# A change to a kernel

A Trainium2 kernel in raw Bass. Each change is traced through the code before it is run; then its result is given, and at the end why.

## The inputs

From the reference program:

~~~python
D_MODEL = 1024
BATCH = 1
SEQ = 256
DEPTH = 2
N_MIXERS = 2
PLE_DIM = 256
FFN_HIDDEN = ((8 * D_MODEL // 3 + 255) // 256) * 256
DA_HEADS = 8
DA_HEAD_DIM = D_MODEL // (2 * DA_HEADS)
Q_BLOCK = 128
NA_HEADS = 16
NA_HEAD_DIM = D_MODEL // NA_HEADS
GRID_W = 64
NA_KR = 8
NA_KC = 16
NORM_EPS = 1e-6
SUBLN_EPS = 1e-5
N_EVEN = (DEPTH + 1) // 2
N_ODD = DEPTH // 2
HEAD_DIM = 64
CONV_W = 3
A_W = D_MODEL // 2
B_W = D_MODEL - A_W
POOL_WINDOWS = (2, 4, 8, 16)
N_POOL = len(POOL_WINDOWS)
POOL_G = B_W // N_POOL
EV_IN_W = 3 * A_W + B_W
MIX_W = A_W + B_W
H_FOX = D_MODEL // (2 * HEAD_DIM)
H_MOBA = D_MODEL // (2 * HEAD_DIM)
H_ATT = H_FOX + H_MOBA
ATT_W = H_ATT * HEAD_DIM
OD_IN_W = 3 * ATT_W + H_FOX
ATTN_SCALE = HEAD_DIM ** -0.5
FOX_Q_BLOCK = 128
MOBA_BLOCK = 256
MOBA_TOPK = 3
MOBA_Q_CHUNK = 32
T5_BUCKETS = 32
T5_MAX_DIST = 128
FORGET_BIAS_INIT = 2.0
D_FF = 2816
RMS_EPS = 1e-6
_drawn_inputs = setup_inputs
def setup_inputs(seed=0):
    out = dict(first_inputs(seed))
    for name, value in second_inputs(seed + 1).items():
        if name != "x":
            out[name + "_2"] = value
    return out
def setup_inputs(seed=0):
    import zlib
    import numpy as np
    out = dict(_drawn_inputs(seed))
    spreads = {}
    factors = {'norm_ple': 5.121,
     'da_lambda_k1': 8.0,
     'da_lambda_q2': 8.0,
     'na_b_qkv': 3.552,
     'ffn_conv_b_2': 7.629}
    for name, (base, spread) in spreads.items():
        noise = np.random.default_rng([zlib.crc32(name.encode()), seed]).standard_normal(out[name].shape)
        drawn = base * np.exp(spread * noise) if base else spread * noise
        out[name] = jnp.asarray(drawn.astype(out[name].dtype))
    for name, factor in factors.items():
        out[name] = (out[name] * factor).astype(out[name].dtype)
    return out
~~~

## The kernel

This version passes the check below. Parts that the changes do not touch are left out, as marked.

~~~python
from contextlib import ExitStack
import numpy as np
import concourse.bass as bass
from concourse import mybir
F32 = mybir.dt.float32
F32R = mybir.dt.float32r
ALU = mybir.AluOpType
ACT = mybir.ActivationFunctionType
X = mybir.AxisListType.X
P = 128
D = 1024
S = 256
KT = D // P
TT = S // P
FFN = 2816
FT = FFN // P
HEADS = 16
PAIRS = HEADS // 2
DH = 64
GRID_W = 64
LAM_INIT = 0.2
MASKED = -1e30
RPB_ROW = GRID_W
RPB_HEAD = 15 * RPB_ROW
RPB_LEAD = 512
RPB_SIZE = 2 * RPB_LEAD + HEADS * RPB_HEAD
RING = 3
CHUNK = KT * 256
NORM_EPS = 1e-6
SUBLN_EPS = 1e-5
COL_BQK, COL_EVCONV, COL_PSCALE = 0, 16, 28
COL_CONV = (32, 32 + 3 * FT)
COL_CONVB = (32 + 6 * FT, 32 + 7 * FT)
COL_SUBLN = 32 + 8 * FT
COL_BF = COL_SUBLN + 1
NCOLS = COL_BF + 1
C_ID, C_COLM, C_CAUS, C_SEL, NCONST = 0, 128, 192, 576, 592
F_W = 64
def make_plan():
    plan = []
    for layer in (0, 1):
# ... lines 42 to 52 left out
PLAN, START, NCHUNKS = make_plan()
KIND = {name: kind for name, kind, _ in PLAN}
COUNT = {name: n for name, _, n in PLAN}
D_TILES = (8, 8, 6)
def last(name):
    return START[name] + COUNT[name] - 1
def width(c):
    for name, kind, n in PLAN:
        if START[name] <= c < START[name] + n:
            if name == "f3":
                return KT * F_W
            return 256 * D_TILES[(c - START[name]) % 3] if kind == "D" else CHUNK
FOURS = [name for name, _, _ in PLAN if name[:2] in ("wo", "v0", "v1", "v3") or name == "evout"]
FOURTH = {name: 3 * n for n, name in enumerate(FOURS)}
NORMS = ("mix0", "ffn0", "ple0", "mix1", "ffn1", "ple1", "mix2", "ffn2", "mix3", "ffn3", "final")
NORM = {name: n for n, name in enumerate(NORMS)}
MID = NORM["mix2"]
GAM = {name: 8 * n for n, name in enumerate(
    ("mix0", "ffn0", "ple0", "mix1", "ffn1", "ple1", "fin1", "mix2", "ffn2", "mix3", "ffn3",
     "final"))}
XBUF = {"mix0": 0, "ffn0": 1, "ple0": 1, "mix1": 0, "ffn1": 1, "ple1": 1, "mix2": 0, "ffn2": 0,
        "mix3": 0, "ffn3": 1, "final": 1}
def sums_of(n):
    return 2 if n == MID else 1
def sq_base(n):
    return 4 * n + (4 if n > MID else 0)
def add_base(n):
    return 3 * n + (3 if n > MID else 0)
UNITS = 2 * PAIRS
SC_BASE = (0, UNITS, 2 * UNITS)
TR_BASE = (0, PAIRS, PAIRS + UNITS)
PV_BASE = (0, PAIRS, 2 * PAIRS)
STEPS = 2 * (8 + 4)
MIX_BASE = {"wo0": 0, "wo1": 8, "evout": 16, "wo3": 19}
ATTENTIONS = (("qk0", "wo0", "v0"), ("qk1", "wo1", "v1"), ("qk3", "wo3", "v3"))
O_BUF, N_BUF = 0, 1
COPY_BASE = {"qk0": 0, "qk1": 8, "ev": 16, "qk3": 24}
SS = 4
SUM_AT = {"v0": (2, 0), "v1": (2, 0), "v3": (1, 1)}
SPREAD_AT = {"v0": (3, 0), "v1": (2, 1), "v3": (2, 1)}
V_BANKS = (1, 2, 3, 5)
QK_BANKS = (0, 1, 2)
WO_BANKS = (0, 1, 2, 3)
PROJ_BANKS = (2, 3, 5, 6)
GATE_BANKS = (7, 0, 1, 7)
EV_BANKS = (2, 3, 5)
EVOUT_BANKS = (0, 1, 6, 7)
F3_BANK = 6
FFN_BANKS = (((5, 6), (0, 1), (2, 3)), ((5, 6), (0, 1), (2, 3)), (2, 3, 5), (5, 6, 7))
DOWN_BANKS = ((0, 2, 5, 0), (0, 2, 5, 0), (0, 6, 0, 6), (0, 2, 0, 2))
def mixer_kernel(nc, w, cols, consts, evconst, out):
    with ExitStack() as ctx:
        def sb(name, shape, dt=F32, c=ctx):
            return c.enter_context(nc.sbuf_tensor(name, shape, dt))
        def sem(name):
            return ctx.enter_context(nc.semaphore(name))
        raw = sb("raw", [P, RING, CHUNK])
        whi = sb("whi", [P, RING, CHUNK], F32R)
        wlo = sb("wlo", [P, RING, CHUNK], F32R)
        h = sb("h", [P, KT, S])
        with ExitStack() as c:
            xs = [sb(f"x{i}", [P, KT, 2, S], F32R, c) for i in range(2)]
        with ExitStack() as c:
            spare = [sb(f"spare{i}", [P, KT, 2, S], F32, c) for i in range(2)]
        ctx.enter_context(nc.sbuf_tensor("x_region", [P, 2 * KT * 2 * S], F32))
        with ExitStack() as c:
            nab = sb("nab", [P, HEADS, 6 * GRID_W], F32, c)
        with ExitStack() as c:
            t5b = sb("t5b", [P, 8, 384], F32, c)
            t5row = sb("t5row", [8, 384], F32, c)
            onehot = sb("onehot", [32, 384], F32, c)
            fmov = sb("fmov", [P, 8, S], F32, c)
            relb = sb("relb", [32, 8], F32, c)
        with ExitStack() as c:
# ... lines 127 to 129 left out
        ctx.enter_context(nc.sbuf_tensor("bias_region", [P, HEADS * 6 * GRID_W], F32))
        with ExitStack() as c:
            hid = sb("hid", [P, FT, 2, S], F32R, c)
            gu = sb("gu", [P, RING, 2, S], F32, c)
            acc = sb("acc", [P, RING, S], F32, c)
        with ExitStack() as c:
# ... lines 136 to 149 left out
        ctx.enter_context(nc.sbuf_tensor("mix_region", [P, region], F32))
        sq = sb("sq", [P, 2, 2 * S])
        ssum = sb("ssum", [P, 2, 2 * S])
        rst = sb("rst", [P, S])
# ... lines 154 to 165 left out
        ps = ctx.enter_context(nc.psum_tensor("ps", [P, 8, 512], F32))
# ... lines 167 to 173 left out
        w_used = sem("w_used")
# ... lines 175 to 210 left out
        part_ok = sem("part_ok")
        sum_ok = sem("sum_ok")
        gu_ok = sem("gu_ok")
# ... lines 214 to 217 left out
        mul_ok = sem("mul_ok")
# ... lines 219 to 248 left out
        d_step = sem("d_step")
        g_step = sem("g_step")
        t5_rows = nc.dram_tensor("t5_rows", [8 * 384], F32, kind="Internal").ap()
        t5_dram = nc.dram_tensor("t5_scratch", [P, 8 * 384], F32, kind="Internal").ap()
# ... lines 253 to 255 left out
        def pcol(i):
            return col[:, i:i + 1]
        def gamma(name, k):
            if name == "mix2":
                return gmid[:, 0, k:k + 1]
            return gcol[:, GAM[name] + k:GAM[name] + k + 1]
        def bank(b):
            return ps[:, b, :]
        def hpair(p):
            return h[:, 2 * p:2 * p + 2, :].rearrange("p k t -> p (k t)")
        def over2(r):
            return r.unsqueeze(1).to_broadcast([P, 2, S])
        def slot8(t, c, n=256):
            return t[:, c % RING, 0:KT * n].rearrange("p (k n) -> p k n", k=KT)
        def slot2(t, c):
            return t[:, c % RING, :].rearrange("p (k n) -> p k n", k=2)
        def other(name):
            return xs[1 - XBUF[name]]
        def scaled_pair(p):
            return probT[:, p % 2, :].rearrange("p (k t) -> p k t", k=2)
        def p_parts(layer):
            b = other(f"ple{layer}")
            return spare[1 - XBUF[f"ple{layer}"]][:, 2, :, :], b[:, 0:2, 0, :], b[:, 0:2, 1, :]
        def chunk_sources(name, i):
            W = w[name]
# ... lines 281 to 298 left out
        def chunk_slots(name, i):
            c = START[name] + i
            if KIND[name] in "TG":
                return [slot2(raw, c)[:, a:a + 1, :] for a in range(2)]
            s8 = slot8(raw, c, F_W if name == "f3" else 256)
            n = D_TILES[i % 3] if KIND[name] == "D" else KT
            return [s8[:, 0:n // 2, :], s8[:, n // 2:n, :]]
        EV_ORDER = (6, 7, 2, 3, 4, 5, 0, 1)
        EVOUT_ORDER = (2, 3, 0, 1)
        def qk_tile(i):
            return 8 * (i % 2) + 2 * (i // 2)
        def earlier(turn, jj, n):
            if isinstance(turn, int) and RING * turn + jj < n:
                return None
            return (turn, jj - n) if jj >= n else (turn - 1, jj - n + RING)
        def ffn_chunks(engine, body):
            for jj in range(RING):
                body(0, jj)
            with engine.Fori(1, FT // RING) as turn:
                for jj in range(RING):
                    body(turn, jj)
            body(FT // RING, 0)
        def hg_pair(p):
            return spare[1][:, 2 * p:2 * p + 2, 0, :]
        def y_pair(p):
            return spare[1][:, 2 * p:2 * p + 2, 1, :]
        def gu_gate(i):
            return gu[:, i % RING, :, :].rearrange("p a b -> p (a b)")
        block = ctx.enter_context(nc.Block())
        @block.sync
        def _(sp):
            sp.dma_start(gcol[:], w["gammas"]).then_inc(gcol_in, 16)
            def load_x(p):
                sp.dma_start(h[:, 2 * p:2 * p + 2, :],
                             w["x"][2 * p * P:(2 * p + 2) * P, :].rearrange("(k p) t -> p k t", p=P)
                             ).then_inc(x0_in[p], 16)
            def load_chunk(name, i):
                src, dst = chunk_sources(name, i), chunk_slots(name, i)
                c = START[name] + i
                for a in range(2):
                    sp.dma_start(dst[a], src[a]).then_inc(w_in[c % RING] if c else w0_in[a], 16)
# ... lines 340 to 346 left out
            def ffn_chunk(name):
                c0 = START[name]
                def load(turn, jj):
                    j = RING * turn + jj
                    sp.wait_ge(w_lo, c0 - RING + 1 + j)
                    for a in range(2):
                        src = w[name][a][:, bass.ds(P * j, P)].rearrange("(k p) n -> p k n", p=P)
                        sp.dma_start(slot8(raw, c0 + jj)[:, :, P * a:P * (a + 1)], src
                                     ).then_inc(w_in[(c0 + jj) % RING], 16)
                return load
            for name, kind, n in PLAN:
# ... lines 358 to 371 left out
        def _(gp):
            steps = [0]
            def link(ins):
                steps[0] += 1
                ins.then_inc(g_step, 1)
                gp.wait_ge(g_step, steps[0])
# ... lines 378 to 382 left out
            def add_squares(name):
                n = NORM[name]
                per = sums_of(n)
                for p in range(1, 4):
                    for s in range(per):
# ... lines 388 to 406 left out
                        nc.gpsimd.tensor_tensor(total[:, 0:S], total[:, 0:S], more[:, S:2 * S],
                                                ALU.add).then_inc(add_ok, 1)
            def rstd(name):
                n = NORM[name]
# ... lines 411 to 423 left out
            def load_p(layer):
                gp.dma_start(p_parts(layer)[0],
                             w["p"][layer].rearrange("(k p) t -> p k t", p=P)).then_inc(p_in, 16)
# ... lines 427 to 430 left out
            nc.gpsimd.tensor_scalar(gmid[:, 1, :], gcol[:, GAM["fin1"]:GAM["fin1"] + KT],
                                    D ** -0.5, None, ALU.mult).then_inc(gmid_ok, 1)
            rstd("mix0")
            gp.wait_ge(const_in, 32)
# ... lines 435 to 438 left out
            def load_neighbourhood(h0):
                rpb = w["rpb"]
                for r in range(2):
                    src = bass.AP(tensor=rpb.tensor, offset=RPB_LEAD + RPB_HEAD * h0 + RPB_ROW * (5 - r) + 15,
                                  ap=[[RPB_SIZE - 1, GRID_W], [RPB_HEAD, 2], [1, 6 * GRID_W]])
                    gp.dma_start(nab[GRID_W * r:GRID_W * (r + 1), h0:h0 + 2, :], src
                                 ).then_inc(nab_in, 16)
            for layer in range(2):
# ... lines 447 to 458 left out
                if layer == 0:
                    for piece in range(HEADS // 2):
                        gp.wait_ge(w_used, START["ffn0"] + 4 + 2 * piece)
                        load_neighbourhood(2 * piece)
                    gp.wait_ge(nab_in, 16 * HEADS)
                    gp.wait_ge(w_used, START["down0"])
                    mask = colmask.unsqueeze(1).to_broadcast([P, 6, GRID_W])
                    for head in range(HEADS):
# ... lines 467 to 501 left out
            gp.wait_ge(t5_back, 32)
            gp.wait_ge(w_used, START["down2"])
            for head in range(8):
                ins = nc.gpsimd.tensor_tensor(t5b[:, head, :], t5b[:, head, :], causal, ALU.add)
# ... lines 506 to 514 left out
        def _(ac):
            steps = [0]
            def link(ins):
                steps[0] += 1
                ins.then_inc(a_step, 1)
                ac.wait_ge(a_step, steps[0])
            def split(c, turn=0):
                if c >= NCHUNKS:
                    return
                ac.wait_ge(w_in[c % RING], 32 * (c // RING + (c % RING > 0)) + 32 * turn)
                if c >= RING:
                    ac.wait_ge(w_used, c - RING + 1 + RING * turn)
                n = width(c)
                nc.scalar.copy(whi[:, c % RING, 0:n], raw[:, c % RING, 0:n]).then_inc(w_hi, 1)
            def split_first(a):
                ac.wait_ge(w0_in[a], 16)
                cs = slice(a * D, (a + 1) * D)
                nc.scalar.copy(whi[:, 0, cs], raw[:, 0, cs]).then_inc(w_hi if a else w0_hi, 1)
            def splits(name, skip=0):
                for i in range(COUNT[name] - skip):
                    split(START[name] + i + RING)
            def split_p(layer):
                praw, phi, _ = p_parts(layer)
                ac.wait_ge(p_in, 16 * (layer + 1))
                nc.scalar.copy(phi, praw).then_inc(p_hi, 1)
            def h_ready(name, p):
                n = NORM[name]
                if n:
                    ac.wait_ge(h_ok, 4 * (n - 1) + p + 1)
                else:
                    ac.wait_ge(x0_in[p], 16)
            def take_x(name, p):
                h_ready(name, p)
                for k in range(2 * p, 2 * p + 2):
                    nc.scalar.activation(xs[XBUF[name]][:, k, 0, :], h[:, k, :], ACT.Copy,
                                         scale=gamma(name, k)).then_inc(x_hi, 1)
# ... lines 551 to 571 left out
            def pair(name, p):
                take_x(name, p)
                squares(name, p)
            def scaled_hi(a):
                for p in range(4):
                    ac.wait_ge(xn_ok, 4 * a + p + 1)
                    nc.scalar.copy(xs[N_BUF][:, 2 * p:2 * p + 2, 0, :], scaled_pair(p)
                                   ).then_inc(xn_hi, 1)
            def copy_out(name, i):
                c = START[name] + i
                src = bank(QK_BANKS[i % RING])
                ac.wait_ge(w_used, c + 1)
                if name == "qk1":
                    if i == 0:
# ... lines 586 to 596 left out
            def attention(a):
# ... lines 598 to 600 left out
                def exps(u):
                    ac.wait_ge(max_ok, base + u + 1)
                    for t in range(TT):
                        off, n = span(a, t)
                        ins = nc.scalar.activation(prob[:, u % 4, off:off + n],
                                                   prob[:, u % 4, off:off + n], ACT.Exp,
                                                   bias=nmax[:, u, t:t + 1],
                                                   accum_out=sums[:, u, t:t + 1])
                    ins.then_inc(exp_ok, 1)
                def take_T(u):
                    k = TR_BASE[a] + u
                    ac.wait_ge(prob_tr, k + 1)
                    if k >= 2:
                        ac.wait_ge(pv_out, k - 1 if a == 0 else PV_BASE[a] + u // 2)
                    n = 512 if a < 2 else 384
                    nc.scalar.copy(probT[:, k % 2, 0:n], bank(6)[:, 0:n]).then_inc(probT_ok, 1)
                def square_o(j):
                    ac.wait_ge(pv_out, j + 1)
                    for t in range(TT):
                        ins = nc.scalar.activation(osq[:, t, :], bank(7)[:, t * P:(t + 1) * P],
                                                   ACT.Square, accum_out=ostat[:, 0, j, t:t + 1])
                    ins.then_inc(o_sq, 1)
                def take_o(j):
                    if a == 0:
                        if j == 0:
                            ac.wait_ge(cst_ok, 1)
                        ac.wait_ge(o_tr, j + 1)
                        nc.scalar.activation(ob[:, j, 0, :], bank(7)[:, S:2 * S], ACT.Copy,
                                             scale=pcol(COL_SUBLN)).then_inc(mix_hi, 1)
                    else:
                        ac.wait_ge(pv_out, PV_BASE[a] + j + 1)
                        nc.scalar.copy(ob[:, j, 0, :], bank(7)[:, 0:S]).then_inc(mix_hi, 1)
                for s in range(STEPS):
                    j = (s - 4) // 2
# ... lines 635 to 656 left out
                    if s == STEPS - 2:
                        split(START[qk] + s // 2 - 1 + RING)
            def ffn(layer):
                name = f"ffn{layer}"
                conv = layer >= 2
                c0, base = START[name], FT * layer
                def value(jj):
                    return acc[:, jj:jj + 1, :] if conv else gu[:, jj:jj + 1, 0, :]
                def hi(turn, jj):
                    j = RING * turn + jj
                    ac.wait_ge(mul_ok, base + 1 + j)
                    nc.scalar.copy(hid[:, bass.ds(j, 1), 0, :], value(jj)).then_inc(hid_hi, 1)
                def silu(turn, jj):
                    j = RING * turn + jj
                    if conv:
                        ac.wait_ge(conv_ok, FT * (layer - 2) + 1 + j)
                        at = acc[:, jj, :]
                    else:
                        ac.wait_ge(gu_ok, base + 1 + j)
                        at = gu[:, jj, 0, :]
                    nc.scalar.activation(at, at, ACT.Silu).then_inc(silu_ok, 1)
                def chunk(turn, jj):
                    j = RING * turn + jj
                    one, two, three = (earlier(turn, jj, n) for n in (1, 2, 3))
                    if conv:
                        split(c0 + jj + RING, turn)
                        ac.wait_ge(gu_ok, base + 1 + j)
                        if three:
                            ac.wait_ge(hid_lo, base + 1 + three[1] + RING * three[0])
                        tap = col[:, bass.ds(COL_CONV[layer - 2] + 2 + 3 * j, 1)]
                        nc.scalar.activation(acc[:, jj, :], gu[:, jj, 0, :], ACT.Identity,
                                             bias=col[:, bass.ds(COL_CONVB[layer - 2] + j, 1)],
                                             scale=tap).then_inc(conv_a, 1)
                        if one:
                            silu(*one)
                        if two:
                            hi(*two)
                        return
                    b0 = FFN_BANKS[layer][jj][0]
                    ac.wait_ge(w_used, c0 + 1 + j)
                    if three:
                        ac.wait_ge(hid_lo, base + 1 + three[1] + RING * three[0])
                    nc.scalar.copy(gu[:, jj, :, :], ps[:, b0:b0 + 2, S:2 * S]
                                   ).then_inc(part_ok, 1)
                    split(c0 + jj + RING, turn)
                    silu(turn, jj)
                    if one:
                        hi(*one)
                ffn_chunks(ac, chunk)
                if conv:
                    silu(FT // RING, 0)
                    hi(FT // RING - 1, RING - 1)
                hi(FT // RING, 0)
            def down(layer, name):
                for i in range(12):
                    if i % 3 == 2:
                        if name == "final" and i == 11:
                            h_ready(name, 3)
                            squares(name, 3)
                            final_scale(3)
                        elif name == "final":
                            h_ready(name, i // 3)
                            squares(name, i // 3)
                            final_scale(i // 3)
                        else:
                            pair(name, i // 3)
                    split(START[f"down{layer}"] + i + RING)
            def final_scale(p):
                for f in range(2):
                    ins = nc.scalar.activation(hg_pair(p)[:, f, :], h[:, 2 * p + f, :], ACT.Copy,
                                               scale=gamma("final", 2 * p + f))
                ins.then_inc(hg_ok, 1)
# ... lines 729 to 773 left out
            def pool_hi(g0):
                ac.wait_ge(pool_out, g0 + 2)
                for g in range(g0, g0 + 2):
                    ins = nc.scalar.activation(eb[:, 4 + g, 0, :], bank(EVOUT_BANKS[g])[:, 0:S],
                                               ACT.Copy, scale=pcol(COL_PSCALE + g))
                ins.then_inc(mix_hi, 1)
# ... lines 780 to 784 left out
            ac.wait_ge(ya_ok, 1)
            nc.scalar.copy(eb[:, 0:4, 0, :], ya[:]).then_inc(mix_hi, 1)
            splits("evout", 2)
            for p in range(4):
# ... lines 789 to 798 left out
            cf = START["f3"]
            ac.wait_ge(w_used, cf + 1)
            link(nc.scalar.activation(osb_f(prob)[0], bank(F3_BANK)[:, 0:S], ACT.Abs,
                                      bias=pcol(COL_BF)))
# ... lines 803 to 813 left out
        def _(ve):
            steps = [0]
            def link(ins):
                steps[0] += 1
                ins.then_inc(d_step, 1)
                ve.wait_ge(d_step, steps[0])
            def split(c, turn=0):
                if c >= NCHUNKS:
                    return
                ve.wait_ge(w_hi, c + 1 + RING * turn)
                n = width(c)
                nc.vector.tensor_tensor(wlo[:, c % RING, 0:n], raw[:, c % RING, 0:n],
                                        whi[:, c % RING, 0:n].bitcast(F32), ALU.subtract
                                        ).then_inc(w_lo, 1)
            def split_first(a):
                ve.wait_ge(w_hi if a else w0_hi, 1)
                cs = slice(a * D, (a + 1) * D)
                nc.vector.tensor_tensor(wlo[:, 0, cs], raw[:, 0, cs], whi[:, 0, cs].bitcast(F32),
                                        ALU.subtract).then_inc(w_lo if a else w0_lo, 1)
            def splits(name, skip=0):
                for i in range(COUNT[name] - skip):
                    split(START[name] + i + RING)
            def split_p(layer):
                praw, phi, plo = p_parts(layer)
                ve.wait_ge(p_hi, layer + 1)
                nc.vector.tensor_tensor(plo, praw, phi.bitcast(F32), ALU.subtract
                                        ).then_inc(p_lo, 1)
            def lo_x(name, p):
                n, x = NORM[name], xs[XBUF[name]]
                for k in range(2 * p, 2 * p + 2):
                    ve.wait_ge(x_hi, 8 * n + k + 1)
                    nc.vector.scalar_tensor_tensor(
                        out=x[:, k, 1, :], in0=h[:, k, :], scalar=gamma(name, k),
                        in1=x[:, k, 0, :].bitcast(F32), op0=ALU.mult, op1=ALU.subtract
                        ).then_inc(x_lo, 1)
            def means(name):
                n, ss = NORM[name], bank(SS)
                ve.wait_ge(ss_out, n + 1)
                if n == MID:
                    nc.vector.tensor_copy(tiny[:, 10:12], ss[:, 2:4])
                nc.vector.tensor_scalar(tiny[:, 8:10], ss[:, 0:2], NORM_EPS, None, ALU.add
                                        ).then_inc(mean_ok, 1)
            def diagonals(name):
                n = NORM[name]
                ve.wait_ge(pow_ok, n + 1)
                for s in range(sums_of(n)):
                    r = tiny[:, 12:14] if s else tiny[:, 6:8]
                    ins = nc.vector.tensor_tensor(
                        sq[:, s, 0:S].rearrange("p (t q) -> p t q", t=TT),
                        ident.unsqueeze(1).to_broadcast([P, TT, P]),
                        r.unsqueeze(2).to_broadcast([P, TT, P]), ALU.mult)
                ins.then_inc(diag_ok, 1)
            def take_r(name):
                ve.wait_ge(r_out, NORM[name] + 1)
                link(nc.vector.tensor_copy(rst[:], bank(SS)[:, S:2 * S]))
            def rstd(name):
                means(name)
                diagonals(name)
                take_r(name)
            def update(wname, banks, name, p):
                if p < 3:
                    ve.wait_ge(part_out, FOURTH[wname] + p + 1)
                else:
                    ve.wait_ge(w_used, last(wname) + 1)
                nc.vector.tensor_tensor(hpair(p), bank(banks[p]), hpair(p), ALU.add
                                        ).then_inc(h_ok, 1)
            def take_v(a):
                name = ATTENTIONS[a][2]
                for t in range(TT):
                    for n in range(2):
# ... lines 884 to 886 left out
                        else:
                            ve.wait_ge(w_used, last(name) + 1)
                        to, src = v[:, t, n * 512:(n + 1) * 512], bank(V_BANKS[i])
                        if a == 1:
# ... lines 891 to 898 left out
            def updates(wname, banks, name):
                update(wname, banks, name, 0)
                for p in range(4):
                    if p < 3:
                        update(wname, banks, name, p + 1)
                    lo_x(name, p)
                split(last(wname) - 1 + RING)
                split(last(wname) + RING)
            def copy_out(i):
                ve.wait_ge(w_used, START["ev"] + i + 1)
                e = EV_ORDER[i]
                if e < 6:
                    dst = z[:, 2 * e:2 * e + 2, :]
                else:
                    dst = pool[:, 0, 2 * e - 12:2 * e - 10, 16:16 + S]
                src = bank(EV_BANKS[i % 3]).rearrange("p (f t) -> p f t", f=2)
                nc.vector.tensor_tensor(dst, src, over2(rst[:]), ALU.mult).then_inc(copied, 1)
            def scaled(a, p):
                name = ("mix0", "mix1", "mix3")[a]
                if p >= 2:
                    ve.wait_ge(xn_lo, 4 * a + p - 1)
                for f in range(2):
                    k = 2 * p + f
                    ins = nc.vector.scalar_tensor_tensor(
                        out=scaled_pair(p)[:, f, :], in0=h[:, k, :], scalar=gamma(name, k),
                        in1=rst[:], op0=ALU.mult, op1=ALU.mult)
                ins.then_inc(xn_ok, 1)
            def scaled_lo(a, p):
                x = xs[N_BUF][:, 2 * p:2 * p + 2, :, :]
                ve.wait_ge(xn_hi, 4 * a + p + 1)
                nc.vector.tensor_tensor(x[:, :, 1, :], scaled_pair(p), x[:, :, 0, :].bitcast(F32),
                                        ALU.subtract).then_inc(xn_lo, 1)
# ... lines 931 to 951 left out
            def attention(a):
# ... lines 953 to 955 left out
                def bias_max(u):
                    ve.wait_ge(sc_out, base + u + 1)
                    if a == 0:
                        if u >= 4:
# ... lines 960 to 991 left out
                def link_free(ins, k):
                    ins.then_inc(sc_free, 1)
                    ve.wait_ge(sc_free, k + 1)
                def normalise(u):
                    ve.wait_ge(exp_ok, base + u + 1)
                    link(nc.vector.reciprocal(rsum[:, u, :], sums[:, u, :]))
                    if a == 0:
# ... lines 999 to 1021 left out
                def norm_o(j):
                    ve.wait_ge(o_rstd, j + 1)
                    if j:
                        ve.wait_ge(o_tr, j)
                    for t in range(TT):
                        ins = nc.vector.tensor_scalar(onrm[:, t, :], bank(7)[:, t * P:(t + 1) * P],
                                                      ostat[:, 2, j, t:t + 1], None, ALU.mult)
                    ins.then_inc(o_norm, 1)
                def lo_out(j):
                    ve.wait_ge(mix_hi, MIX_BASE[wo] + j + 1)
                    if a == 0:
                        ins = nc.vector.scalar_tensor_tensor(
                            out=ob[:, j, 1, :], in0=bank(7)[:, S:2 * S], scalar=pcol(COL_SUBLN),
                            in1=ob[:, j, 0, :].bitcast(F32), op0=ALU.mult, op1=ALU.subtract)
                    else:
                        ins = nc.vector.tensor_tensor(ob[:, j, 1, :], bank(7)[:, 0:S],
                                                      ob[:, j, 0, :].bitcast(F32), ALU.subtract)
                    ins.then_inc(mix_lo, 1)
# ... lines 1040 to 1066 left out
            def ffn(layer):
                name = f"ffn{layer}"
                conv = layer >= 2
                c0, base = START[name], FT * layer
                def value(jj):
                    return acc[:, jj:jj + 1, :] if conv else gu[:, jj:jj + 1, 0, :]
                def lo(turn, jj):
                    j = RING * turn + jj
                    ve.wait_ge(hid_hi, base + 1 + j)
                    nc.vector.tensor_tensor(hid[:, bass.ds(j, 1), 1, :], value(jj),
                                            hid[:, bass.ds(j, 1), 0, :].bitcast(F32), ALU.subtract
                                            ).then_inc(hid_lo, 1)
                def mul(turn, jj):
                    j = RING * turn + jj
                    ve.wait_ge(silu_ok, base + 1 + j)
                    at = acc[:, jj, :] if conv else gu[:, jj, 0, :]
                    nc.vector.tensor_tensor(at, at, gu[:, jj, 1, :], ALU.mult).then_inc(mul_ok, 1)
                def taps(turn, jj):
                    j = RING * turn + jj
                    def tap(i):
                        return col[:, bass.ds(COL_CONV[layer - 2] + i + 3 * j, 1)]
                    a, n = acc[:, jj, :], FT * (layer - 2) + 1 + j
                    ve.wait_ge(conv_a, n)
                    nc.vector.scalar_tensor_tensor(
                        out=a[:, 1:S], in0=gu[:, jj, 0, 0:S - 1], scalar=tap(1),
                        in1=a[:, 1:S], op0=ALU.mult, op1=ALU.add).then_inc(conv_b, 1)
                    ve.wait_ge(conv_b, n)
                    nc.vector.scalar_tensor_tensor(
                        out=a[:, 2:S], in0=gu[:, jj, 0, 0:S - 2], scalar=tap(0),
                        in1=a[:, 2:S], op0=ALU.mult, op1=ALU.add).then_inc(conv_ok, 1)
                def chunk(turn, jj):
                    j = RING * turn + jj
                    one, two, three = (earlier(turn, jj, n) for n in (1, 2, 3))
                    g = gu[:, jj, :, :]
                    if conv:
                        ve.wait_ge(w_used, c0 + 1 + j)
                        if three:
                            ve.wait_ge(mul_ok, base + 1 + three[1] + RING * three[0])
                        b = bank(FFN_BANKS[layer][jj]).rearrange("p (f t) -> p f t", f=2)
                        nc.vector.tensor_tensor(g, b, over2(rst[:]), ALU.mult).then_inc(gu_ok, 1)
                        if one:
                            taps(*one)
                        split(c0 + jj + RING, turn)
                        if one:
                            mul(*one)
                        if two:
                            lo(*two)
                        return
                    if one:
                        mul(*one)
                    if two:
                        lo(*two)
                    b0 = FFN_BANKS[layer][jj][0]
                    n = FT * layer + 1 + j
                    ve.wait_ge(part_ok, n)
                    nc.vector.tensor_tensor(g, ps[:, b0:b0 + 2, 0:S], g, ALU.add
                                            ).then_inc(sum_ok, 1)
                    ve.wait_ge(sum_ok, n)
                    nc.vector.tensor_tensor(g, g, over2(rst[:]), ALU.mult).then_inc(gu_ok, 1)
                    split(c0 + jj + RING, turn)
                ffn_chunks(ve, chunk)
                if conv:
                    taps(FT // RING, 0)
                mul(FT // RING, 0)
                lo(FT // RING - 1, RING - 1)
                lo(FT // RING, 0)
            def down(layer, name):
                for i in range(12):
                    if i % 3 == 2:
                        p = i // 3
                        b0 = DOWN_BANKS[layer][p]
                        ve.wait_ge(w_used, START[f"down{layer}"] + i + 1)
                        hp = h[:, 2 * p:2 * p + 2, :]
                        link(nc.vector.tensor_tensor(hp, ps[:, b0:b0 + 2, 0:S], hp, ALU.add))
                        nc.vector.tensor_tensor(hp, ps[:, b0:b0 + 2, S:2 * S], hp, ALU.add
                                                ).then_inc(h_ok, 1)
                        if name != "final":
                            lo_x(name, p)
                    split(START[f"down{layer}"] + i + RING)
# ... lines 1146 to 1162 left out
            for layer in range(2):
# ... lines 1164 to 1176 left out
                for i in range(4):
                    ve.wait_ge(w_used, START[gate] + i + 1)
                    src = bank(GATE_BANKS[i]).rearrange("p (f t) -> p f t", f=2)
                    nc.vector.tensor_tensor(gu[:, i % RING, :, :], src, over2(rst[:]), ALU.mult
# ... lines 1181 to 1198 left out
            def pool_lo(g0):
                ve.wait_ge(mix_hi, MIX_BASE["evout"] + 1 + g0 // 2)
                for g in range(g0, g0 + 2):
                    ins = nc.vector.scalar_tensor_tensor(
                        out=eb[:, 4 + g, 1, :], in0=bank(EVOUT_BANKS[g])[:, 0:S],
                        scalar=pcol(COL_PSCALE + g), in1=eb[:, 4 + g, 0, :].bitcast(F32),
                        op0=ALU.mult, op1=ALU.subtract)
                ins.then_inc(mix_lo, 1)
            def final_first(k0):
                for k in range(k0, k0 + 4):
                    ins = nc.vector.scalar_tensor_tensor(
                        out=h[:, k, :], in0=h[:, k, :], scalar=gamma("fin1", k), in1=r1,
                        op0=ALU.mult, op1=ALU.mult)
                link(ins)
# ... lines 1213 to 1278 left out
        def _(pe):
            mm = nc.tensor.matmul
            def x_ready(name, k):
                pe.wait_ge(x_lo, 8 * NORM[name] + k + 1)
            def sum_squares(name):
                n = NORM[name]
                pe.wait_ge(add_ok, add_base(n + 1))
                if n == 0:
                    pe.wait_ge(ones_ok, 1)
                for s in range(sums_of(n)):
                    for t in range(TT):
                        ins = mm(bank(SS)[:, 2 * s + t:2 * s + t + 1],
                                 ssum[:, s, t * P:(t + 1) * P], ones[:, 0:1], start=True, stop=True)
                ins.then_inc(ss_out, 1)
            def spread_r(name):
                n = NORM[name]
                pe.wait_ge(diag_ok, n + 1)
                for s in range(sums_of(n)):
                    at = 0 if s else S
                    ins = mm(bank(SS)[:, at:at + S], ones[:], sq[:, s, 0:S], start=True, stop=True)
                ins.then_inc(r_out, 1)
            def three(dst, hi, lo, x, start, stop):
                mm(dst, hi, x[:, 0, :], start=start, stop=False)
                mm(dst, hi, x[:, 1, :], start=False, stop=False)
                return mm(dst, lo, x[:, 0, :], start=False, stop=stop)
            def two(dst, hi, lo, x, start, stop):
                if stop:
                    mm(dst[:, 0:S], lo, x[:, 0, :], start=False, stop=False)
                    return mm(dst, hi, x.rearrange("p a t -> p (a t)"), start=start, stop=True)
                mm(dst, hi, x.rearrange("p a t -> p (a t)"), start=start, stop=False)
                return mm(dst[:, 0:S], lo, x[:, 0, :], start=False, stop=False)
            def f_tile(b, c, f, x, between=None, turn=0, ready=None):
                hi, lo = slot8(whi, c), slot8(wlo, c)
                pe.wait_ge(w_lo, c + 1 + RING * turn)
# ... lines 1313 to 1320 left out
                if f == 1:
                    ins.then_inc(w_used, 1)
            def f_chunk(b, c, name, fresh=False, turn=0, middle=None):
                x = xs[XBUF[name]]
                if not fresh:
                    for f in range(2):
                        if f and middle:
                            middle()
                        f_tile(b, c, f, x, turn=turn)
                    return
                hi, lo = slot8(whi, c), slot8(wlo, c)
                pe.wait_ge(w_lo, c + 1)
                for k in range(KT):
                    x_ready(name, k)
                    for f in range(2):
                        cs = slice(f * P, (f + 1) * P)
                        ins = three(bank(b)[:, f * S:(f + 1) * S], hi[:, k, cs], lo[:, k, cs],
                                    x[:, k, :, :], k == 0 and f == 0, k == KT - 1 and f == 1)
                ins.then_inc(w_used, 1)
            def f_pair(banks, c, name):
                x = xs[XBUF[name]]
                for k0, k1 in ((0, 4), (4, 6), (6, KT)):
                    for i in range(2):
# ... lines 1344 to 1352 left out
                        if k1 == KT:
                            ins.then_inc(w_used, 1)
            def wide_chunk(banks, c, x, nk, fresh=None, turn=0, start=True, stop=True,
                           middle=None):
                hi, lo = slot8(whi, c), slot8(wlo, c)
                pe.wait_ge(w_lo, c + 1 + RING * turn)
                def piece(k, f):
                    cs = slice(f * P, (f + 1) * P)
                    return two(bank(banks[f]), hi[:, k, cs], lo[:, k, cs], x[:, k, :, :],
                               start and k == 0, stop and k == nk - 1)
                if fresh:
                    for k in range(nk):
                        x_ready(fresh, k)
                        for f in range(2):
                            ins = piece(k, f)
                else:
                    for f in range(2):
                        if f and middle:
                            middle()
                        for k in range(nk):
                            ins = piece(k, f)
                ins.then_inc(w_used, 1)
            def g_tile(banks, c, kk, d, x, start, stop):
                hi, lo = slot2(whi, c), slot2(wlo, c)
                ds = slice(d * P, (d + 1) * P)
                return three(bank(banks[d // 2])[:, (d % 2) * S:(d % 2 + 1) * S], hi[:, kk, ds],
                             lo[:, kk, ds], x, start, stop)
            def g_piece(name, banks, i, kk, x, between=None):
                c = START[name] + i
                pe.wait_ge(w_lo, c + 1)
                for d in range(KT):
                    if between and d == 4:
                        between()
                    ins = g_tile(banks, c, kk, d, x, i == 0 and kk == 0 and d % 2 == 0, False)
                if kk == 1:
                    ins.then_inc(w_used, 1)
            def g_last(name, banks, x, ds, between=None):
                c = last(name)
                pe.wait_ge(w_lo, c + 1)
                for d in ds:
                    if between and d == ds[2]:
                        between()
                    for kk in range(2):
                        ins = g_tile(banks, c, kk, d, x[kk], False, kk == 1 and d % 2 == 1)
                    if d == KT - 1:
                        ins.then_inc(w_used, 1)
                    elif d % 2 == 1:
                        ins.then_inc(part_out, 1)
            def t_op(name, xname):
# ... lines 1402 to 1404 left out
                for i in range(4):
# ... lines 1406 to 1409 left out
                    def piece(kk, t, n):
                        k = 2 * i + kk
                        ts, cs = slice(t * P, (t + 1) * P), slice(n * 512, (n + 1) * 512)
                        dst, end = bank(V_BANKS[2 * t + n]), k == KT - 1
                        mm(dst, x[:, k, 0, ts], hi[:, kk, cs], start=(k == 0), stop=False)
                        mm(dst, x[:, k, 0, ts], lo[:, kk, cs], start=False, stop=False)
                        return mm(dst, x[:, k, 1, ts], hi[:, kk, cs], start=False, stop=end)
                    if i < 3:
                        for kk in range(2):
# ... lines 1419 to 1421 left out
                            if (i, kk) == SUM_AT[name]:
                                sum_squares(xname)
                            if (i, kk) == SPREAD_AT[name]:
                                spread_r(xname)
                            for t in range(TT):
                                for n in range(2):
                                    ins = piece(kk, t, n)
                        ins.then_inc(w_used, 1)
                        continue
                    x_ready(xname, KT - 1)
                    if SPREAD_AT[name][0] == 3:
                        spread_r(xname)
                    for t in range(TT):
                        for n in range(2):
                            for kk in range(2):
                                ins = piece(kk, t, n)
                            ins.then_inc(w_used if t == 1 and n == 1 else part_out, 1)
            def ffn(layer):
                name = f"ffn{layer}"
                c0 = START[name]
                def chunk(turn, jj):
                    first = isinstance(turn, int) and turn == 0
                    fresh = first and jj == 0
                    if not first:
                        pe.wait_ge(sum_ok if layer < 2 else gu_ok,
                                   FT * layer + 1 + jj + RING * (turn - 1))
                    elif jj:
                        pe.wait_ge(h_ok, 4 * NORM[name])
                    b = FFN_BANKS[layer][jj]
                    middle = None
                    if first and jj == 1:
                        middle = lambda: sum_squares(name)
                    if first and jj == 2:
                        spread_r(name)
                    if layer < 2:
                        wide_chunk(b, c0 + jj, xs[XBUF[name]], KT, name if fresh else None,
                                   turn, middle=middle)
                    else:
                        f_chunk(b, c0 + jj, name, fresh, turn, middle)
                ffn_chunks(pe, chunk)
            def down(layer, name):
                base = FT * layer
                for i in range(12):
                    g, part = i // 3, i % 3
                    if g == 0:
                        pe.wait_ge(hid_lo, base + 8 * part + D_TILES[part])
                    if part == 0 and layer < 2 and g < 3:
                        pe.wait_ge(sum_ok, base + FT - 2 + g)
                    if part == 0 and g >= 2:
                        pe.wait_ge(h_ok, 4 * (NORM[name] - 1) + g - 1)
                    b0 = DOWN_BANKS[layer][g]
                    wide_chunk((b0, b0 + 1), START[f"down{layer}"] + i,
                               hid[:, 8 * part:8 * part + D_TILES[part], :, :], D_TILES[part],
                               start=part == 0, stop=part == 2)
            def attention(a):
                base, units = SC_BASE[a], UNITS
                qk, wo, _ = ATTENTIONS[a]
                x, ob = xs[N_BUF], xs[O_BUF]
                def scores(j):
                    if j % 2 == 0:
                        pe.wait_ge(copied, COPY_BASE[qk] + j + 2)
                    if j:
                        pe.wait_ge(sc_free, base + 2 * j)
                    forget = a == 2 and j < 4
                    for t in range(TT):
                        off, n = span(a, t)
                        ts = slice(t * P, (t + 1) * P)
                        for m in range(2):
                            rows = slice(DH * m, DH * (m + 1))
                            ins = mm(bank(4 + m)[:, off:off + n], qkT[rows, j, ts],
                                     qkT[rows, 8 + j, 0:n], start=True, stop=not forget)
# ... lines 1493 to 1543 left out
                def o_transposes(j):
                    pe.wait_ge(o_norm, j + 1)
                    for t in range(TT):
                        ins = nc.tensor.transpose(bank(7)[:, S + t * P:S + (t + 1) * P],
                                                  onrm[:, t, :], ident)
                    ins.then_inc(o_tr, 1)
# ... lines 1550 to 1600 left out
            for layer in range(2):
# ... lines 1602 to 1610 left out
                for d in range(KT):
                    for kk in range(2):
                        ins = g_tile(PROJ_BANKS, c, kk, d, pb[:, kk, :, :], kk == 0, kk == 1)
                ins.then_inc(w_used, 1)
                sum_squares(ple)
                for i in range(4):
# ... lines 1617 to 1652 left out
            for k in range(KT):
                if k % 2 == 0:
                    pe.wait_ge(xn_lo, 4 * 2 + k // 2 + 1)
                ins = three(bank(F3_BANK)[0:F_W, 0:S], hi[:, k, :], lo[:, k, :],
                            xs[N_BUF][:, k, :, :], k == 0, k == KT - 1)
            ins.then_inc(w_used, 1)
            attention(2)
            ffn(3)
# ... lines 1661 to 1663 left out
def span(a, t):
    return (t * S, S) if a < 2 else ((0, P) if t == 0 else (P, S))
def tcol(a, kt, t):
    return kt * S + t * P if a < 2 or kt == 0 else S
def osb_f(prob):
    return prob[:, 0, 0:S], prob[:, 1, 0:S]
def constants():
# ... lines 1671 to 1678 left out
    c[:, C_COLM:C_COLM + GRID_W] = np.where(np.tile(inside, (2, 1)), 0.0, MASKED)
# ... lines 1680 to 1693 left out
def by_tile(a):
    a = a.reshape(a.shape[0] // P, P, -1)
    return a.transpose(1, 0, 2).reshape(P, -1)
def kernel(**inputs):
# ... lines 1698 to 1740 left out
    w = {k: nc.dram_tensor(f"in_{k}", a.shape, mybir.dt.from_np(a.dtype),
                           kind="ExternalInput").ap() for k, a in arrays.items()}
    out = nc.dram_tensor("out", (D, S), F32, kind="ExternalOutput").ap()
    for layer, (qkv, wo) in enumerate((("da_w_qkv", "da_w_o"), ("na_w_qkv", "na_w_o"))):
# ... lines 1745 to 1749 left out
    for layer in (2, 3):
# ... lines 1751 to 1760 left out
~~~

## The check

Each version is built for the chip and then run in the instruction-level simulator with its race detector on. The run must end, and the outputs must be finite and agree with the reference within bounds. A version can fail by a data race, a semaphore race, a deadlock, NaN or inf, wrong values, a read of memory that it has not written, or a refusal by the build. The simulator fills memory that was never written with NaN and refuses most reads of bytes that still belong to an earlier tile.

## Change 1, to the kernel above

~~~diff
--- before.py
+++ after.py
@@ -98,8 +98,10 @@
 EV_BANKS = (2, 3, 5)
 EVOUT_BANKS = (0, 1, 6, 7)
 F3_BANK = 6
-FFN_BANKS = (((5, 6), (0, 1), (2, 3)), ((5, 6), (0, 1), (2, 3)), (2, 3, 5), (5, 6, 7))
-DOWN_BANKS = ((0, 2, 5, 0), (0, 2, 5, 0), (0, 6, 0, 6), (0, 2, 0, 2))
+WIDE = ("ffn0", "ffn1", "ffn2", "ffn3", "down0", "down1", "down2", "down3")
+FFN_BANKS = (((5, 6), (0, 1), (2, 3)), ((5, 6), (0, 1), (2, 3)), ((2, 3), (0, 1), (5, 6)),
+             ((5, 6), (0, 1), (2, 3)))
+DOWN_BANKS = ((0, 2, 5, 0), (0, 2, 5, 0), (0, 5, 2, 6), (0, 2, 5, 0))
 def mixer_kernel(nc, w, cols, consts, evconst, out):
     with ExitStack() as ctx:
         def sb(name, shape, dt=F32, c=ctx):
@@ -678,7 +680,13 @@
                 def chunk(turn, jj):
                     j = RING * turn + jj
                     one, two, three = (earlier(turn, jj, n) for n in (1, 2, 3))
+                    b0 = FFN_BANKS[layer][jj][0]
                     if conv:
+                        ac.wait_ge(w_used, c0 + 1 + j)
+                        if three:
+                            ac.wait_ge(mul_ok, base + 1 + three[1] + RING * three[0])
+                        nc.scalar.copy(gu[:, jj, :, :], ps[:, b0:b0 + 2, S:2 * S]
+                                       ).then_inc(part_ok, 1)
                         split(c0 + jj + RING, turn)
                         ac.wait_ge(gu_ok, base + 1 + j)
                         if three:
@@ -692,7 +700,6 @@
                         if two:
                             hi(*two)
                         return
-                    b0 = FFN_BANKS[layer][jj][0]
                     ac.wait_ge(w_used, c0 + 1 + j)
                     if three:
                         ac.wait_ge(hid_lo, base + 1 + three[1] + RING * three[0])
@@ -1098,12 +1105,14 @@
                     j = RING * turn + jj
                     one, two, three = (earlier(turn, jj, n) for n in (1, 2, 3))
                     g = gu[:, jj, :, :]
+                    b0 = FFN_BANKS[layer][jj][0]
+                    n = FT * layer + 1 + j
                     if conv:
-                        ve.wait_ge(w_used, c0 + 1 + j)
-                        if three:
-                            ve.wait_ge(mul_ok, base + 1 + three[1] + RING * three[0])
-                        b = bank(FFN_BANKS[layer][jj]).rearrange("p (f t) -> p f t", f=2)
-                        nc.vector.tensor_tensor(g, b, over2(rst[:]), ALU.mult).then_inc(gu_ok, 1)
+                        ve.wait_ge(part_ok, n)
+                        nc.vector.tensor_tensor(g, ps[:, b0:b0 + 2, 0:S], g, ALU.add
+                                                ).then_inc(sum_ok, 1)
+                        ve.wait_ge(sum_ok, n)
+                        nc.vector.tensor_tensor(g, g, over2(rst[:]), ALU.mult).then_inc(gu_ok, 1)
                         if one:
                             taps(*one)
                         split(c0 + jj + RING, turn)
@@ -1116,8 +1125,6 @@
                         mul(*one)
                     if two:
                         lo(*two)
-                    b0 = FFN_BANKS[layer][jj][0]
-                    n = FT * layer + 1 + j
                     ve.wait_ge(part_ok, n)
                     nc.vector.tensor_tensor(g, ps[:, b0:b0 + 2, 0:S], g, ALU.add
                                             ).then_inc(sum_ok, 1)
@@ -1443,8 +1450,7 @@
                     first = isinstance(turn, int) and turn == 0
                     fresh = first and jj == 0
                     if not first:
-                        pe.wait_ge(sum_ok if layer < 2 else gu_ok,
-                                   FT * layer + 1 + jj + RING * (turn - 1))
+                        pe.wait_ge(sum_ok, FT * layer + 1 + jj + RING * (turn - 1))
                     elif jj:
                         pe.wait_ge(h_ok, 4 * NORM[name])
                     b = FFN_BANKS[layer][jj]
@@ -1453,11 +1459,8 @@
                         middle = lambda: sum_squares(name)
                     if first and jj == 2:
                         spread_r(name)
-                    if layer < 2:
-                        wide_chunk(b, c0 + jj, xs[XBUF[name]], KT, name if fresh else None,
-                                   turn, middle=middle)
-                    else:
-                        f_chunk(b, c0 + jj, name, fresh, turn, middle)
+                    wide_chunk(b, c0 + jj, xs[XBUF[name]], KT, name if fresh else None,
+                               turn, middle=middle)
                 ffn_chunks(pe, chunk)
             def down(layer, name):
                 base = FT * layer
@@ -1465,7 +1468,7 @@
                     g, part = i // 3, i % 3
                     if g == 0:
                         pe.wait_ge(hid_lo, base + 8 * part + D_TILES[part])
-                    if part == 0 and layer < 2 and g < 3:
+                    if part == 0 and g < 3:
                         pe.wait_ge(sum_ok, base + FT - 2 + g)
                     if part == 0 and g >= 2:
                         pe.wait_ge(h_ok, 4 * (NORM[name] - 1) + g - 1)
~~~

### Trace

1. Hunks in order.
 - Bank tables: a new name `WIDE`; `FFN_BANKS[2]` becomes ((2,3),(0,1),(5,6)), `FFN_BANKS[3]` becomes ((5,6),(0,1),(2,3)); `DOWN_BANKS[2]` becomes (0,5,2,6), `[3]` becomes (0,2,5,0).
 - ScalarE conv `chunk`: waits on `w_used` and `mul_ok`, copies `ps[:, b0:b0 + 2, S:2 * S]` to `gu[:, jj]`, increments `part_ok`. `b0` moves up.
 - VectorE conv `chunk`: waits on `part_ok`, adds the low halves (`sum_ok`), scales by `rst` (`gu_ok`); the old `w_used` and `mul_ok` waits go. `b0`, `n` move up.
 - TensorE `ffn`: every layer waits on `sum_ok` and uses `wide_chunk`.
 - TensorE `down`: the `sum_ok` wait applies to all layers.

2. `WIDE`: no printed line reads it, so it has no effect.

3. Layout. Does `wide_chunk` leave what the readers expect? For f = 0 and 1, `two(bank(banks[f]), ...)` streams `x.rearrange("p a t -> p (a t)")`, 512 columns, one bank. Columns 0:256 get hi·x_hi plus lo·x_hi; columns 256:512 get hi·x_lo. Those are the same three products that `three` formed. The copy takes the upper halves of two banks, shape [P,2,S], into `gu[:, jj, :, :]`; the add brings in the lower halves. So f=0 lands in `gu[:, jj, 0, :]` and f=1 in `gu[:, jj, 1, :]`, as with the former `over2` multiply. `b0:b0+2` matches every consecutive pair in the table. The first matmul of each bank has start on the whole 512 columns; the `lo` matmul that follows has start False and adds. For k=7 the lo matmul precedes the closing hi one, still accumulating. Values agree.

4. Semaphore bases. Do `part_ok` and `sum_ok` have the right starting count in layer 2? Layers 0 and 1 each give 22 of each, so 44 before layer 2; chunk 0 there waits for 2·22+1 = 45, and layer 3 starts at 67. Layer 1 already relied on base 22 after the gate phase of layer 0. Each is incremented by one engine, once per chunk. The new waits ask for exactly the increment of the chunk concerned.

5. Overwriting `gu`. At j=3, jj=0, ScalarE waits for `mul_ok >= base + 1`, which is mul of chunk 0. That `mul` waited on `silu_ok`, which waited on `conv_ok`, which follows both taps' reads of `gu[:, 0, 0, :]`; the taps waited on `conv_a`, so ScalarE's own read of `gu` is over too. In a loop turn t, `earlier` gives (t-1, jj), count base+1+jj+3(t-1); for j=21, (6,0), base+19. All reads of the slot are finished. The in-place add waits on `part_ok >= n`, and the scale waits on `sum_ok >= n`.

6. First write of `gu` per layer. Formerly VectorE wrote it, after `rst`; now ScalarE writes once `w_used >= c0+1`. Could old tenants of `mix_region` still be in use? Some overlay lines are left out. Chunk 0 on TensorE is fresh and waits `x_ready` up to k=7, hence VectorE's last `lo_x`, which follows `update` number 3, which waited for the last evout or wo3 matmul. So TensorE's operand reads and VectorE's earlier work there precede the write, and so does ScalarE's, through the `x_hi` that each `lo_x` waits for. Chunk 0 also reads x complete in both halves.

7. Deadlock trial. ScalarE chunk j waits on mul(j-3). VectorE issues that in its chunk j-2, after gu(j-2), taps(j-3) and split(j+1). It needs silu(j-3), issued in ScalarE chunk j-2 after `gu_ok` of j-2; and it needs `w_hi` of chunk j+1, issued by ScalarE's split in chunk j-2 before that wait. All precede ScalarE chunk j. VectorE chunk j needs `part_ok` j, whose copy waits only for TensorE and mul(j-3). For j=0, VectorE needs `rst` first: `sum_squares` runs in the middle of chunk 1 and `spread_r` before chunk 2, both on pre-split weights, neither needing `sum_ok`. At j=3 TensorE waits for sum 0, which by then is reachable. For j=21 the tail still issues taps, mul, silu and hi as before. The order has no cycle.

8. Banks within `ffn`. Chunk j+3 rewrites pair jj after `sum_ok` of chunk j; that add followed `part_ok`, so both ScalarE's and VectorE's reads are complete. Bank 4 (SS) is in no pair. While one pair is read, TensorE writes others; the two readers of a pair are serialised by `part_ok`, which answers the Trainium skill's PSUM bank-collision rule.

9. Entry to layer 2. Chunk 0 uses banks 2,3; their earlier printed user is `ev` (EV_BANKS 2,3,5), copied out by VectorE before the evout updates that `x_ready` implies. Chunks 1 and 2 use 0,1 and 5,6 after `pe.wait_ge(h_ok, 4 * NORM[name])`, so all evout reads of 0,1,6,7 are over. Entry to layer 3: chunk 0 takes 5,6, attention banks whose results fed wo3, already consumed; 0,1 and 2,3 are WO_BANKS, released by the same `h_ok` wait. Some attention lines are left out; ffn0 after wo0 has this same bank pattern, and `take_T` gives `probT_ok` upstream of the PV products.

10. `down`. g=0,1,2 wait for base+20, +21, +22, that is chunks 19 (jj=1), 20 (jj=2), 21 (jj=0). Layer 2: g0 banks 0,1 = jj 1; g1 banks 5,6 = jj 2; g2 banks 2,3 = jj 0. Layer 3: 0,1; 2,3; 5,6, likewise matching. g=3 of layer 2 uses 6,7: bank 6 was g1's, and `h_ok` of pairs 0 and 1 is waited for. g=3 of layer 3 reuses 0,1, pair 0's, also covered.

11. Exit of layer 2. v3 writes V_BANKS 1,2,3,5 from k=0, perhaps needing only x pair 0. Is g2's result in 2,3 read by then? VectorE issues update 2 at i=8 and only afterwards `split(START + 11)`; TensorE's i=11 waits for that chunk's `w_lo`. VectorE is strict FIFO, so pair 2 was read before v3 starts, and with it pair 1 in bank 5. Banks 6,7 of pair 3 are not V banks; F3_BANK 6 comes after v3's `x_ready(xname, KT - 1)`, which follows update 3. That closes it without the left-out lines of `t_op`.

12. Operands: ScalarE copies fp32 PSUM to SBUF; VectorE takes one PSUM input and one SBUF input; N=512 fills one bank. All are legal.

13. Weighing: no fault found. The riskiest new access is v3's write to banks 2,3 after down2's third group; the order update 2, then split of chunk 11, then `pe.wait_ge(w_lo, c + 1 + RING * turn)` closes it. Left-out lines leave a small remainder. The forecast is a pass.

Verdict before the run: it passes the check (chance of passing: 90 in 100).

### Result

The version passed the check. It also gave the right result on a Trainium2 chip.

## Why change 1 passed

A near version failed with a data race:

~~~text
PsumBankConflict: PSUM bank conflict (core 0): DVE READ(ps) and the earlier PE WRITE(ps) both use PSUM bank 1, partitions 0-31, and nothing orders them: the earlier instruction is PE instruction #5843 and engine DVE is only synchronized with PE instructions through #5840.
Prior Instruction I-9714 :  PE Matmult out=[dt.float32@ps_set+512:[[4096, 128], [1, 512]]] in=[dt.float32r@whi_set:[[6144, 128], [1, 512]], dt.float32r@x0_set+256:[[4096, 128], [1, 128]]] start_tensor_calc=False stop_tensor_calc=False tile_size=(128, 128) tile_position=(0, 0) 
[cut]
~~~

From that version to this one:

~~~diff
--- before.py
+++ after.py
@@ -102,5 +102,5 @@
 FFN_BANKS = (((5, 6), (0, 1), (2, 3)), ((5, 6), (0, 1), (2, 3)), ((2, 3), (0, 1), (5, 6)),
              ((5, 6), (0, 1), (2, 3)))
-DOWN_BANKS = ((0, 2, 5, 0), (0, 2, 5, 0), (0, 5, 2, 0), (0, 2, 5, 0))
+DOWN_BANKS = ((0, 2, 5, 0), (0, 2, 5, 0), (0, 5, 2, 6), (0, 2, 5, 0))
 def mixer_kernel(nc, w, cols, consts, evconst, out):
     with ExitStack() as ctx:
~~~

The tightest place is the exit of `down(2, ...)`. As soon as its last group ends, v3's first matmuls write `V_BANKS` 1, 2, 3, 5, while VectorE still has pair 3 to add out of PSUM.

`DOWN_BANKS[2] = (0, 5, 2, 6)` keeps this right: pair 3 lies in banks 6 and 7, which v3 does not write. Pairs 0 to 2 each take at least one of v3's banks, but VectorE's adds of pair 2 at i=8 precede `split(START[...] + 8 + RING)`, chunk 11's low half. TensorE needs that for `w_lo` before i=11, hence before v3.

The near version had `(0, 5, 2, 0)`, with pair 3 in banks 0 and 1. The message's PE #5843 writes bank 1 (`ps_set+512`, 512 columns) from `x0_set+256`: `x[:, 0, 1, 0:128]`, the third matmul of v3's first piece. DVE is synchronised only through #5840, likely chunk 11's last matmul, three earlier. The one line that differs moves only pair 3, so the DVE read is an add of pair 3, whose only wait on TensorE is `w_used` for i=11. The deciding rule, from the message and the Trainium skill's PSUM page: two engines on one bank and quadrant must be ordered.

`(0, 2, 5, 0)` in layer 3, whose pair 3 also reuses banks 0 and 1, is no guide, since no v3 follows there.

The trace in hindsight. The forecast was right. Step 11 decided it: it took the exit into v3, closed pairs 1 and 2 by chunk 11's `w_lo`, and noted that "Banks 6,7 of pair 3 are not V banks", which is exactly what the near version broke. Recounts hold: 44 and 45 in step 4, base+19 for j=21 in step 5, base+20 to base+22 in step 10. Steps 6 and 9 leaned partly on left-out overlay and attention lines, and step 11 on left-out ordering of v3 and f3. The pass settles those doubts for the simulator; the chip's right result supports them there.

To carry over. When matmul output groups move to other PSUM banks, compare the last group's banks with those the next phase writes first; the last group has no later weight chunk of its own phase to order its reads.
